# A change to a kernel

A Trainium2 kernel in raw Bass. Each change is traced through the code before it is run; then its result is given, and at the end why.

## The inputs

From the reference program:

~~~python
D_MODEL = 1024
BATCH = 1
SEQ = 512
DEPTH = 2
A_HEADS = 4
A_DK = 64
A_DV = 64
B_HEADS = 8
B_GROUPS = 2
B_HPG = B_HEADS // B_GROUPS
B_DH = 64
C_HEADS = 4
C_DH = 64
MIX_WIDTH = A_HEADS * A_DV + B_HEADS * B_DH + C_HEADS * C_DH
D_FF = 4 * D_MODEL
ROPE_THETA = 500000.0
ROT_DIM = B_DH // 4
EPS = 1e-6
NEG_BIG = -1e30
POS_BIG = 1e30
TINY = 1e-30
HGRN_CHUNK = 64
CMP_BLOCK = 32
CMP_STRIDE = 16
CMP_HIDDEN = 128
SEL_BLOCK = 64
SEL_TOPK = 16
WINDOW = 512
NSA_QBLOCK = 64
FOX_QBLOCK = 128
IN_SPLIT = (
    A_HEADS * A_DK, A_HEADS * A_DK, A_HEADS * A_DV, A_HEADS * A_DV,
    B_HEADS * B_DH,
    B_GROUPS * B_DH, B_GROUPS * B_DH,
    B_GROUPS * B_DH, B_GROUPS * B_DH,
    B_GROUPS * B_DH, B_GROUPS * B_DH,
    3 * B_HEADS,
    C_HEADS * C_DH, C_HEADS * C_DH, C_HEADS * C_DH, C_HEADS,
)
IN_WIDTH = sum(IN_SPLIT)
GRID_W = 64
Q_BLOCK = 128
A_HEAD_DIM = 64
A_ROT = A_HEAD_DIM // 4
A_Q = A_HEADS * 2 * A_HEAD_DIM
A_K = A_HEADS * 2 * A_HEAD_DIM
B_NOPE = 64
def setup_inputs(seed=0):
    out = dict(first_inputs(seed))
    for name, value in second_inputs(seed + 1).items():
        if name != "x":
            out[name + "_2"] = value
    return out
def setup_inputs(seed=0):
    import zlib
    import numpy as np
    out = dict(_drawn_inputs(seed))
    spreads = {}
    factors = {'hgrn_lb_logits': 2.873,
     'hgrn_onorm_g': 4.092,
     'nsa_qn_g': 8.0,
     'nsa_kn_g': 8.0,
     'nsa_cmp_pos': 5.445,
     'fox_qn_g': 5.579,
     'fox_kn_g': 6.067,
     'fox_fb': 27.41,
     'even_lam_q1_2': 7.242,
     'even_lam_k1_2': 8.0,
     'even_lam_q2_2': 8.0,
     'even_lam_k2_2': 6.391,
     'even_subln_g_2': 33.202,
     'even_q_norm_g_2': 8.0,
     'even_w_uq_2': 2.927,
     'even_kv_norm_g_2': 8.0,
     'odd_rel_bias_2': 43.86,
     'b_router_group_2': 6.918,
     'b_router_expert_2': 20.98}
    for name, (base, spread) in spreads.items():
        noise = np.random.default_rng([zlib.crc32(name.encode()), seed]).standard_normal(out[name].shape)
        drawn = base * np.exp(spread * noise) if base else spread * noise
        out[name] = jnp.asarray(drawn.astype(out[name].dtype))
    for name, factor in factors.items():
        out[name] = (out[name] * factor).astype(out[name].dtype)
    return out
~~~

## The kernel

This version passes the check below. Parts that the changes do not touch are left out, as marked.

~~~python
import math
from contextlib import ExitStack
import concourse.bass as bass
from concourse import mybir
F32 = mybir.dt.float32
U32 = mybir.dt.uint32
ALU = mybir.AluOpType
ACT = mybir.ActivationFunctionType
AX = mybir.AxisListType
ADD, SUB, MUL, MAX, MIN = ALU.add, ALU.subtract, ALU.mult, ALU.max, ALU.min
NEG = -1e30
TINY = 1e-30
S, D = 512, 1024
CAP = 128
NBLK = (S - CAP + 127) // 128
ROWS = CAP + 128 * NBLK
NE = 32
BIG = 1 << 20
OFF = {}
_o = 0
for _n, _w in (("ident", 128), ("mask", 512), ("utri", 128), ("ustr", 128), ("ones", 128), ("hm", 1024),
               ("rope", 64), ("ropec", 16), ("cmadd", 128), ("cmmul", 128), ("tokid", 8)):
    OFF[_n] = (_o, _w)
    _o += _w
NCONST = _o
def constants():
    import numpy as np
    c = np.zeros((128, NCONST), np.float32)
    def at(name):
        o, w = OFF[name]
        return c[:, o:o + w]
    p = np.arange(128)
    at("ident")[:] = np.eye(128)
    at("mask")[:] = np.where(np.arange(512)[None, :] - 384 <= p[:, None], 0.0, NEG)
    at("utri")[:] = (p[:, None] <= p[None, :])
    at("ustr")[:] = (p[:, None] < p[None, :])
    at("ones")[:] = 1.0
    hm = at("hm").reshape(128, 8, 128)
    hm[:, 0] = np.eye(128)
    for i in range(7):
        L = 1 << i
        s, t = p[:, None], p[None, :]
        hm[:, 1 + i] = (s // (2 * L) == t // (2 * L)) & (s // L % 2 == 0) & (t // L % 2 == 1)
    c[:, OFF["hm"][0]:OFF["hm"][0] + 1024] = hm.reshape(128, 1024)
    inv = np.float32(500000.0) ** (-np.arange(0, 16, 2, dtype=np.float32) / np.float32(16))
    ang = np.arange(S, dtype=np.float32)[:, None] * inv[None, :].astype(np.float32)
    r = np.stack([np.cos(ang), np.sin(ang)], 1).reshape(4, 128, 16).transpose(1, 0, 2)
# ... lines 48 to 61 left out
    return {"c_main": c, "c_rope2": np.ascontiguousarray(r2.reshape(128, 128).astype(np.float32)),
            "c_eio": np.tile(np.arange(32, dtype=np.float32)[None, :], (128, 1)),
            "c_big": np.full((ROWS, NE), BIG, np.uint32)}
class Sem:
    def __init__(self, handle):
        self.h, self.n = handle, 0
    def add(self, k):
        self.n += k
        return (self, self.n)
class Queue:
    def __init__(self, prog, name, chained):
        self.prog, self.name, self.chained = prog, name, chained
        self.sem = prog.sem("q_" + name)
        self.eng = {"pe": prog.nc.tensor, "dve": prog.nc.vector, "act": prog.nc.scalar,
                    "pool": prog.nc.gpsimd, "sp": prog.nc.sync}[name]
        self.seen = {}
    def wait(self, *deps):
        for sem, value in flat(deps):
            if self.seen.get(sem, 0) < value:
                self.seen[sem] = value
                self.eng.wait_ge(sem.h, value)
    def __call__(self, fn, *deps, chain=None):
        chain = self.chained if chain is None else chain
        self.wait(deps, self.last() if chain else ())
        tok = self.sem.add(1)
        fn(self.eng).then_inc(self.sem.h, 1)
        return tok
    def last(self):
        return (self.sem, self.sem.n)
    def dma(self, sem, fn, *deps):
        self.wait(deps)
        tok = sem.add(16)
        fn(self.eng).then_inc(sem.h, 16)
        return tok
def flat(x):
    if isinstance(x, tuple) and len(x) == 2 and isinstance(x[0], Sem):
        if x[1] > 0:
            yield x
        return
    for y in x:
        if y is not None:
            yield from flat(y)
class Ring:
    def __init__(self, bufs, free=()):
        self.bufs = bufs
        self.free = [free for _ in bufs]
        self.held = [False] * len(bufs)
        self.at = 0
    def take(self):
        for _ in self.bufs:
            i = self.at
            self.at = (self.at + 1) % len(self.bufs)
            if not self.held[i]:
                self.held[i] = True
                return i, self.bufs[i], self.free[i]
        raise RuntimeError("all held")
    def give(self, i, *toks):
        self.held[i] = False
        self.free[i] = toks
def run_lagged(units):
    live = []
    units = iter(units)
    more = True
    while more or live:
        if more:
            try:
                live.append(next(units))
            except StopIteration:
                more = False
        nxt = []
        for g in live:
            try:
                next(g)
                nxt.append(g)
            except StopIteration:
                pass
        live = nxt
class Program:
    def __init__(self, nc, ctx, A, out):
        self.nc, self.ctx, self.A, self.out = nc, ctx, A, out
        self.nsem = 0
        self.T = Queue(self, "pe", False)
        self.V = Queue(self, "dve", True)
        self.C = Queue(self, "act", True)
        self.G = Queue(self, "pool", True)
        self.Y = Queue(self, "sp", False)
        self.total = 52900
        self.mem = ctx.enter_context(nc.sbuf_tensor("mem", [128, self.total], F32))
        self.memu = ctx.enter_context(nc.sbuf_tensor("memu", [128, 160], U32))
        self.banks = Ring([ctx.enter_context(nc.psum_tensor(f"ps{i}", [128, 512], F32)) for i in range(8)])
        self.top = 0
    def sem(self, name):
        self.nsem += 1
        return Sem(self.ctx.enter_context(self.nc.semaphore(f"{name}_{self.nsem}")))
    def m(self, off, n, parts=128, p0=0):
        assert off + n <= self.total, (off, n)
        return self.mem[p0:p0 + parts, off:off + n]
    def alloc(self, n):
        o = self.top
        self.top += n
        assert self.top <= self.total, self.top
        return o
    def now(self):
        return (self.T.last(), self.V.last(), self.C.last(), self.G.last())
    def mm(self, out, pairs, *deps, start=True, stop=True, skip=False):
        def fn(e):
            n = len(pairs)
            for i, (a, b) in enumerate(pairs):
                r = e.matmul(out, a, b, start=(start and i == 0), stop=(stop and i == n - 1),
                             skip_group_check=skip)
            return r
        return self.T(fn, *deps)
    def tr(self, items, *deps):
        ident = self.ident
        def fn(e):
            for o, i in items:
                k = i.shape[0]
                r = e.transpose(o, i, ident[0:k, 0:k])
            return r
        return self.T(fn, *deps)
    def tt(self, out, a, b, op, *deps, q=None, **kw):
        return (q or self.V)(lambda e: e.tensor_tensor(out, a, b, op), *deps, **kw)
    def ts(self, out, a, s1, s2, op0, op1=None, *deps, q=None, **kw):
        if op1 is None:
            return (q or self.V)(lambda e: e.tensor_scalar(out, a, s1, None, op0), *deps, **kw)
        return (q or self.V)(lambda e: e.tensor_scalar(out, a, s1, s2, op0, op1), *deps, **kw)
    def stt(self, out, a, s, b, op0, op1, *deps, **kw):
        return self.V(lambda e: e.scalar_tensor_tensor(out, a, s, b, op0, op1), *deps, **kw)
    def act(self, out, a, f, *deps, chain=None, **kw):
        return self.C(lambda e: e.activation(out, a, f, **kw), *deps, chain=chain)
    def red(self, out, a, op, *deps, negate=False):
        return self.V(lambda e: e.tensor_reduce(out, a, AX.X, op, negate=negate), *deps)
    def rec(self, out, a, *deps):
        return self.V(lambda e: e.reciprocal(out, a), *deps)
    def rsqrt(self, x, scale, eps, *deps):
        a = self.ts(x, x, scale, eps, MUL, ADD, *deps)
        a = self.act(x, x, ACT.Sqrt, a)
        return self.rec(x, x, a)
    def copy(self, out, a, *deps, **kw):
        return self.V(lambda e: e.tensor_copy(out, a), *deps, **kw)
    def load(self, pairs, *deps, q=None, name="ld"):
        q = q or self.Y
        s = self.sem(name)
        for o, i in pairs:
            tok = q.dma(s, (lambda o, i: lambda e: e.dma_start(o, i))(o, i), *deps)
        return tok
    def wstart(self, chunks, slots):
        self.chunks, self.wnext, self.wuse = chunks, 0, 0
        self.wsem = {}
        self.wready = {}
        for s in slots:
            self.wissue(s, ())
    def wissue(self, slot, deps):
        if self.wnext >= len(self.chunks):
            return
        i = self.wnext
        self.wnext += 1
        if slot not in self.wsem:
            self.wsem[slot] = self.sem("w")
        for fn in self.chunks[i](self.m(slot, 4096)):
            tok = self.Y.dma(self.wsem[slot], fn, *deps)
        self.wready[i] = (slot, tok)
    def wtake(self):
        slot, tok = self.wready[self.wuse]
        self.wuse += 1
        return slot, self.m(slot, 4096), tok
    def wgive(self, slot, *deps, keep=True):
        if keep:
            self.wissue(slot, deps)
def dram_chunk(src, k, cols, parts=128):
    c0, n = cols
    def make(buf):
        dst = buf[0:parts, 0:k * n].rearrange("p (k n) -> p k n", k=k)
        s = src[:, c0:c0 + n].rearrange("(k p) n -> p k n", p=parts)
        return [lambda e: e.dma_start(dst, s)]
    return make
def bc(ap, axis, n):
    a = ap.unsqueeze(axis)
    sh = list(a.shape)
    sh[axis] = n
    return a.broadcast_to(sh)
def weight_chunks(A):
# ... lines 244 to 249 left out
        for which in range(2):
# ... lines 251 to 259 left out
    for c in range(0, 1952, 512):
        out.append(dram_chunk(w, 8, (c, min(512, 1952 - c))))
    def mla(buf):
        a = buf[:, 0:1536].rearrange("p (k n) -> p k n", k=2)
        return [lambda e: e.dma_start(a, A["even_w_uq_2"][0].rearrange("(k p) n -> p k n", p=128)),
                lambda e: e.dma_start(buf[:, 1536:2560], A["even_w_ukv_2"][0])]
    out.append(mla)
    for n in range(2):
# ... lines 268 to 275 left out
def moe(A, out, l):
    for e in range(NE):
        out.append(dram_chunk(A["w_gate_2"][l, e], 8, (0, 512)))
        out.append(dram_chunk(A["w_up_2"][l, e], 8, (0, 512)))
        out.append(dram_chunk(A["w_down_2"][l, e], 4, (0, 1024)))
def build(nc, A, out):
    ctx = ExitStack()
    with ctx:
        P = Program(nc, ctx, A, out)
        setup(P)
        for l in range(2):
            first_layer(P, l)
        for l in range(2):
            second_layer(P, l)
        finish(P)
def setup(P):
    A = P.A
    P.X = P.m(P.alloc(4096), 4096).rearrange("p (t n) -> p t n", t=4)
    P.HTo = P.alloc(4096)
    P.HT = P.m(P.HTo, 4096).rearrange("p (k n) -> p k n", k=8)
    P.slots = [P.alloc(4096) for _ in range(4)]
    co = P.alloc(NCONST)
    def const(name):
        o, w = OFF[name]
        return P.m(co + o, w)
    P.ident = const("ident")
    P.cmask, P.utri, P.ustr, P.ones = const("mask"), const("utri"), const("ustr"), const("ones")
    P.hm = const("hm").rearrange("p (l n) -> p l n", l=8)
    P.rope = const("rope").rearrange("p (t n) -> p t n", t=4)
    P.ropec = const("ropec")
    P.cmadd = const("cmadd").rearrange("p (t n) -> p t n", t=4)
    P.cmmul = const("cmmul").rearrange("p (t n) -> p t n", t=4)
    P.tokid = const("tokid")
    sm = P.alloc(1120)
    P.g = []
    n = 0
    def take(w):
        nonlocal n
        n += w
        return P.m(sm + n - w, w)
    pairs = [(P.m(co, NCONST), A["c_main"])]
    P.lg = take(4).rearrange("p (j l) -> p j l", j=2)
# ... lines 318 to 329 left out
    P.small = take(160)
    P.lbw = take(24)
    P.eps = take(4)
    assert n <= 1120
    xs = P.sem("x")
    for t in range(4):
        P.xload = P.Y.dma(xs, (lambda t: lambda e: e.dma_start(P.X[:, t, :], A["x"][0, 128 * t:128 * t + 128, :]))(t))
    P.cload = P.load(pairs)
    P.wstart(weight_chunks(A), P.slots)
    P.V(lambda e: e.memset(P.eps[:, 0:1], 0.0))
    P.L0 = P.top
    P.jA = P.m(P.L0, 0 + 512)
    P.V.wait(P.cload, P.xload)
    P.C.wait(P.cload, P.xload, P.V.last())
    P.T.wait(P.cload, P.xload)
    P.G.wait(P.cload, P.xload)
    w = P.lbw[:, 0:4].rearrange("p (j l) -> p j l", j=2)
    mx = P.lbw[:, 4:6]
    P.red(mx, P.lg, MAX)
    t = P.tt(w, P.lg, bc(mx, 2, 2), SUB)
    t = P.act(w, w, ACT.Exp, t)
    P.red(mx, w, ADD, t)
    P.rec(mx, mx)
    P.tt(w, w, bc(mx, 2, 2), MUL)
    P.lb = P.lbw[:, 8:12].rearrange("p (l j) -> p l j", l=2)
# ... lines 355 to 357 left out
    P.olb = P.lbw[:, 12:16].rearrange("p (l j) -> p l j", l=2)
    P.ts(P.olb, P.lb, -1.0, 1.0, MUL, ADD)
def transpose_x(P, scratch, norm=None, deps=()):
    done = []
    ring = Ring([P.m(scratch + 1024 * i, 1024) for i in range(2)], deps)
    for t in range(4):
        if norm is not None:
# ... lines 365 to 368 left out
            src = xn
            rd = P.act(xn, P.X[:, t, :], ACT.Copy, r, scale=ss)
        else:
            src, rd = P.X[:, t, :], P.V.last()
        for half in range(2):
            b, bank, bf = P.banks.take()
            v = bank[:, :].rearrange("p (k n) -> p k n", k=4)
            tk = P.tr([(v[:, k, :], src[:, 128 * (4 * half + k):128 * (4 * half + k) + 128]) for k in range(4)],
                      rd, bf)
            dst = P.HT[:, 4 * half:4 * half + 4, 128 * t:128 * t + 128]
            if norm is not None:
                e = P.tt(dst, v, bc(norm[:, 4 * half:4 * half + 4], 2, 128), MUL, tk, deps)
# ... lines 381 to 386 left out
    return done
def proj_tok(P, LT, lready, k, n, evac, wap, wtok, slot, keep=True, M=4):
    for t in range(M):
        b, bank, bf = P.banks.take()
        o = bank[:, 0:n]
        tk = P.mm(o, [(LT[:, kk, 128 * t:128 * t + 128], wap[:, kk, 0:n]) for kk in range(k)],
                  wtok, bf, lready)
        e = evac(t, o, tk)
        P.banks.give(b, e)
    if slot is not None:
        P.wgive(slot, tk, keep=keep)
    return tk
class Evac:
    def __init__(self, P):
        self.P, self.n = P, 0
    def __call__(self, out, a, *deps):
        self.n += 1
        if self.n % 2:
            return self.P.act(out, a, ACT.Copy, *deps, chain=False)
        return self.P.copy(out, a, *deps, chain=False)
def head_norm(P, x, n, d, gain, scratch, *deps):
    sq = scratch[:, 0:n * d].rearrange("p (n d) -> p n d", n=n)
    ss = P.small[:, 16:16 + n]
    P.tt(sq, x, x, MUL, *deps)
    P.red(ss, sq, ADD)
    P.rsqrt(ss, 1.0 / d, 1e-6)
    np_ = x.shape[0]
    P.tt(x, x, bc(ss, 2, d)[0:np_], MUL)
    return P.tt(x, x, bc(gain, 1, n)[0:np_], MUL)
def rope(P, x, n, half, cs, scratch, *deps):
    p = x.shape[0]
    a = scratch[0:p, 0:n * half].rearrange("p (n d) -> p n d", n=n)
# ... lines 419 to 428 left out
class Rings:
    def __init__(self, P, o, deps):
        def ring(n):
            nonlocal o
            r = Ring([P.m(o + 512 * i, 512) for i in range(n)], deps)
            o += 512 * n
            return r
        self.S, self.E, self.T, self.M = ring(3), ring(4), ring(3), ring(2)
        self.sc = 0
    SIZE = 12 * 512
def softmax_rows(P, R, qk, nk, mask, sums, negm, ready):
    b, bank, bf = P.banks.take()
# ... lines 441 to 455 left out
def turn_and_apply(P, R, ev, ei, eb, x, nk, vf, out, odeps, start, dv):
    n = nk // 128
    b, bank, bf = P.banks.take()
    tk = P.tr([(bank[:, 128 * i:128 * i + 128], eb[:, 128 * i:128 * i + 128]) for i in range(n)], x, bf)
    R.E.give(ei, tk)
    ti, tb, tf = R.T.take()
    c = ev(tb[:, 0:nk], bank[:, 0:nk], tk, tf)
    P.banks.give(b, c)
    yield None
    tk = P.mm(out, [(tb[:, 128 * i:128 * i + 128], vf(i)) for i in range(n)], c, odeps, start=start, skip=True)
    R.T.give(ti, tk)
    yield tk
def first_layer(P, l):
    A, g = P.A, P.g[l]
# ... lines 470 to 472 left out
    PJ = P.m(PJo, 4 * 2588).rearrange("p (t n) -> p t n", t=4)
    MIXo = PJo + 4 * 2588
    MIX = P.m(MIXo, 4096).rearrange("p (t n) -> p t n", t=4)
    W = MIXo + 4096
# ... lines 477 to 481 left out
    slot, buf, wt = P.wtake()
# ... lines 483 to 485 left out
        b, bank, bf = P.banks.take()
# ... lines 487 to 506 left out
        slot, buf, wt = P.wtake()
        w = buf[:, 0:8 * n].rearrange("p (k n) -> p k n", k=8)
        def evac(t, o, tk, c0=c0, n=n):
            r = ev(PJ[:, t, c0:c0 + n], o, tk, ph)
            pjt.append(r)
            return r
# ... lines 513 to 521 left out
    AT = P.m(base, 16384).rearrange("p (k n) -> p k n", k=32)
    R2 = Ring([P.m(W + 2048 + 512 * i, 512) for i in range(3)], ph)
    at = []
    for c in range(8):
        slot, buf, wt = P.wtake()
# ... lines 527 to 537 left out
    for n in range(2):
        acc = [P.banks.take() for _ in range(4)]
        for kq in range(4):
# ... lines 541 to 548 left out
            P.wgive(slot, tk)
def mix_out(P, MIX, evac, keep=True):
    ph = P.now()
    done = []
    for t in range(4):
        for half in range(2):
# ... lines 555 to 566 left out
        slot, buf, wt = P.wtake()
        w = buf.rearrange("p (k n) -> p k n", k=8)
        proj_tok(P, P.HT, done, 8, 512, lambda t, o, tk: evac(t, n, o, tk), w, wt, slot, keep=keep)
def hgrn(P, l, PJ, MIX, hg, pjt, W):
# ... lines 571 to 578 left out
    AR = Ring([P.m(scratch_o + 512 * i, 512) for i in range(3)], P.now())
    used = ()
    def pv(h, items, c, last):
        b, bank, bf = acc[h // 2]
        def fn(e):
            for i, (a, s, t) in enumerate(items):
                o = bank[:, (h % 2) * 256 + 64 * t:(h % 2) * 256 + 64 * t + 64]
                r = e.matmul(o, a, PJ[:, s, 64 * h:64 * h + 64], start=(first[h // 2] and i == 0),
                             stop=(last and i == len(items) - 1), skip_group_check=True)
            return r
        st = first[h // 2]
        def fn2(e, st=st):
            for i, (a, s, t) in enumerate(items):
                o = bank[:, (h % 2) * 256 + 64 * t:(h % 2) * 256 + 64 * t + 64]
                r = e.matmul(o, a, PJ[:, s, 64 * h:64 * h + 64], start=(st and i == 0), stop=True,
                             skip_group_check=True)
            return r
# ... lines 596 to 600 left out
        b, bank, bf = P.banks.take()
        ai, ab, af = AR.take()
        if lev < 8:
            def fn(e):
                for t in range(4):
                    s = slice(128 * t, 128 * t + 128)
                    r = e.matmul(bank[:, s], k[rows, j, s], q[rows, j, s], start=True, stop=True)
                return r
# ... lines 609 to 614 left out
            def fn(e):
                for i, (s, t) in enumerate(((0, 1), (2, 3))):
                    r = e.matmul(bank[:, 128 * i:128 * i + 128], k[rows, j, 128 * s:128 * s + 128],
                                 q[rows, j, 128 * t:128 * t + 128], start=True, stop=True)
                return r
# ... lines 620 to 624 left out
            def fn(e):
                for s in range(2):
                    r = e.matmul(bank[:, 256 * s:256 * s + 256], k[rows, j, 128 * s:128 * s + 128],
                                 q[rows, j, 256:512], start=True, stop=True)
                return r
# ... lines 630 to 638 left out
    def all_units():
# ... lines 640 to 642 left out
        for lev in range(1, 10):
            L = 1 << (lev - 1)
# ... lines 645 to 658 left out
    O = P.m(W, 1024)
# ... lines 660 to 665 left out
    G = P.m(W + 2048, 1024).rearrange("p (t n) -> p t n", t=4)
# ... lines 667 to 673 left out
def nsa(P, l, PJ, MIX, W):
# ... lines 675 to 677 left out
    R = Rings(P, W, ph)
    o = W + Rings.SIZE
    QT = P.m(o, 2048).rearrange("p (i n) -> p i n", i=4)
    KT = P.m(o + 2048, 1024).rearrange("p (i n) -> p i n", i=2)
    TG = P.m(o + 3072, 1024, parts=64).rearrange("p (g n) -> p g n", g=2)
# ... lines 683 to 692 left out
        b, bank, bf = P.banks.take()
# ... lines 694 to 720 left out
    KC = P.m(H0 + 512, 32)
    VB = [P.m(H0 + 544 + 256 * i, 256) for i in range(2)]
# ... lines 723 to 725 left out
    for which in range(2):
        pl = P.load([(pr, P.A["nsa_cmp_pos"][l, which])], P.now())
        b, bank, bf = P.banks.take()
# ... lines 729 to 737 left out
        slot, buf, wt = P.wtake()
        w1 = buf[0:64, :].rearrange("p (l n) -> p l n", l=32)
        b, bank, bf = P.banks.take()
# ... lines 741 to 759 left out
            def fn(e, bank=bank):
                for gg in range(2):
                    r = e.matmul(bank[0:31, 64 * gg:64 * gg + 64], hv[:, gg, 0:31], w2[:, 0, :], start=True, stop=True)
                return r
# ... lines 764 to 783 left out
            def fn(e, bank=bank):
                for gg in range(2):
                    r = e.matmul(bank[:, 64 * gg:64 * gg + 64], hr[:, gg].rearrange("p i n -> p (i n)"), w2[:, 1, :],
                                 start=True, stop=True)
                return r
# ... lines 789 to 795 left out
    SUM = P.m(H0 + 1600, 192)
    TMP = P.m(H0 + 1792, 512)
    def units():
        for t in range(4):
            st = {}
            yield cmp_unit(t, st)
            for kind in range(2):
                yield from (att(t, kind, i, st) for i in range(8))
            yield fin(t, st)
# ... lines 805 to 813 left out
            def fn(e):
                for h in range(4):
                    rows = slice(64 * gg, 64 * gg + 64)
                    r = e.matmul(v[:, h, 0:31], QT[rows, h, 128 * t:128 * t + 128], KC[rows, 0:31],
                                 start=True, stop=True)
                return r
# ... lines 820 to 831 left out
        b, bank, bf = P.banks.take()
# ... lines 833 to 838 left out
        b, bank, bf = P.banks.take()
        def fn(e):
            for gg in range(2):
                r = e.matmul(bank[:, 256 * gg:256 * gg + 256], tb[:, 128 * gg:128 * gg + 128], VB[gg],
                             start=True, stop=True)
            return r
# ... lines 845 to 882 left out
def fox(P, l, PJ, MIX, W):
# ... lines 884 to 886 left out
    R = Rings(P, W, ph)
    o = W + Rings.SIZE
    QT = P.m(o, 1024).rearrange("p (i n) -> p i n", i=2)
    KT = P.m(o + 1024, 1024).rearrange("p (i n) -> p i n", i=2)
    NC = P.m(P.HTo, 2048).rearrange("p (h n) -> p h n", h=4)
# ... lines 892 to 896 left out
        b, bank, bf = P.banks.take()
# ... lines 898 to 915 left out
    b, bank, bf = P.banks.take()
    cq = P.m(H0 + 32, 16)
    def fn(e):
        for t in range(4):
            for j in range(t + 1):
                r = e.matmul(bank[:, 4 * t:4 * t + 4], P.utri if j == t else P.ones, lv[:, j, :],
                             start=(j == 0), stop=(j == t))
        return r
# ... lines 924 to 929 left out
        b, bank, bf = P.banks.take()
        def fn(e, bank=bank):
            for t in range(4):
                for j in range(t + 1):
                    r = e.matmul(bank[:, 128 * t:128 * t + 128], lb[:, 128 * j:128 * j + 128],
                                 P.utri if j == t else P.ones, start=(j == 0), stop=(j == t))
            return r
# ... lines 937 to 940 left out
    SUM = P.m(H0 + 576, 64)
    def units():
        for t in range(4):
            st = {}
            for h in range(4):
                yield att(t, h, st)
            yield fin(t, st)
# ... lines 948 to 967 left out
    def fin(t, st):
        yield
        yield
        yield
        r = SUM[:, 4 * (t % 2):4 * (t % 2) + 4]
        P.rec(r, r, st["tk"], P.C.last())
        ob = st["o"]
        e = P.tt(MIX[:, t, 768:1024].rearrange("p (h d) -> p h d", h=4),
                 ob[1][:, 0:256].rearrange("p (h d) -> p h d", h=4), bc(r, 2, 64), MUL)
        P.banks.give(ob[0], e)
    run_lagged(units())
def layer_norm(P, t, gb, bb, deps, junk):
    x = P.X[:, t, :]
    s = P.small[:, 40 + 4 * t:44 + 4 * t]
    P.red(s[:, 0:1], x, ADD, deps)
    r = P.ts(s[:, 0:1], s[:, 0:1], -1.0 / D, None, MUL)
    a = P.act(x, x, ACT.Identity, r, bias=s[:, 0:1])
    a = P.act(junk, x, ACT.Square, accum_out=s[:, 1:2])
    P.rsqrt(s[:, 1:2], 1.0 / D, 1e-5, a)
    P.ts(x, x, s[:, 1:2], None, MUL)
    P.tt(x, x, gb, MUL)
    return P.tt(x, x, bb, ADD)
def ln_all(P, l, names, o):
    ph = P.now()
    gb, bb = P.m(o, 1024), P.m(o + 1024, 1024)
    junk = P.m(o + 2048, 1024)
    ld = P.load([(gb, P.A[names[0]][l].partition_broadcast(128)), (bb, P.A[names[1]][l].partition_broadcast(128))], ph)
    for t in range(4):
        layer_norm(P, t, gb, bb, (ld, ph), junk)
def second_layer(P, l):
# ... lines 998 to 1001 left out
    if l == 0:
        MIX = even_mixer(P)
    else:
        MIX = odd_mixer(P)
# ... lines 1006 to 1009 left out
def even_mixer(P):
    A = P.A
# ... lines 1012 to 1015 left out
    QKV = P.m(o, 6144).rearrange("p (t n) -> p t n", t=4)
    LC = P.m(o + 6144, 1664).rearrange("p (t n) -> p t n", t=4)
    MIX = P.m(o + 7808, 4096).rearrange("p (t n) -> p t n", t=4)
    ro = o + 11904
    R = Rings(P, ro, ph)
    w0 = ro + Rings.SIZE
    for c in range(4):
        slot, buf, wt = P.wtake()
# ... lines 1024 to 1028 left out
    QT = P.m(w0, 2048).rearrange("p (i n) -> p i n", i=4)
    KT = P.m(w0 + 2048, 2048).rearrange("p (i n) -> p i n", i=4)
    HB = P.HTo
# ... lines 1032 to 1055 left out
        for q, dst, scale in ((0, QT, 0.125), (1, KT, 1.0)):
# ... lines 1057 to 1063 left out
    SUM = P.m(HB + 1416, 64)
    obs = {}
    def units():
        for t in range(4):
            for h in range(4):
                yield att(t, h)
            yield fin(t)
# ... lines 1071 to 1092 left out
    def fin(t):
        yield
        yield
        yield
        ob = obs[t]
        dst = MIX[:, t, 0:512]
        e = P.copy(dst, ob[1][:, :], ob[3], ph)
        P.banks.give(ob[0], e)
        head_norm(P, dst.rearrange("p (h d) -> p h d", h=4), 4, 128, sg, sc)
    run_lagged(units())
    ph = P.now()
    slot, buf, wt = P.wtake()
    wuq = buf[:, 0:1536].rearrange("p (k n) -> p k n", k=2)
    wukv = buf[:, 1536:2560]
    UQ = P.m(o, 3072).rearrange("p (t n) -> p t n", t=4)
    QT2o = o + 3072
    QT2 = P.m(QT2o, 2048, parts=96).rearrange("p (i n) -> p i n", i=4)
    UKV = P.m(w0, 4096).rearrange("p (t n) -> p t n", t=4)
    KT2 = P.m(P.HTo + 2048, 2048, parts=96).rearrange("p (i n) -> p i n", i=4)
    kf = P.m(o + 5120, 384)
    for t in range(4):
# ... lines 1114 to 1116 left out
        b, bank, bf = P.banks.take()
        tk = P.tr([(bank[:, 128 * i:128 * i + 128], LC[:, t, 128 * i:128 * i + 128]) for i in range(3)], r, bf)
        LT = P.m(ro, 384)
# ... lines 1120 to 1132 left out
    scale = (96.0) ** -0.5
    for hg in range(2):
        R = Rings(P, ro, P.now())
        for t in range(4):
            ph = P.now()
            kv = kf.rearrange("p (h d) -> p h d", h=4)
            uk = UKV[:, t, 512 * hg:512 * hg + 512].rearrange("p (h d) -> p h d", h=4)
            P.copy(kv[:, :, 0:64], uk[:, :, 0:64], ph)
            r = P.copy(kv[:, :, 64:96], bc(LC[:, t, 384:416], 1, 4))
            for q in range(2):
                b, bank, bf = P.banks.take()
# ... lines 1144 to 1146 left out
                e = P.act((QT2, KT2)[q][:, :, 128 * t:128 * t + 128],
                          bank[0:96, :].rearrange("p (i n) -> p i n", i=4), ACT.Copy, tk, ph,
                          scale=(scale, 1.0)[q])
                P.banks.give(b, e)
        ready = P.now()
        ob2 = {}
        def att2(t, i):
# ... lines 1154 to 1166 left out
        def fin2(t):
            yield
            yield
            yield
            ob = ob2[t]
            r = SUM[:, 4 * (t % 2):4 * (t % 2) + 4]
            P.rec(r, r, ob[3], P.C.last())
            c0 = 512 + 256 * hg
            e = P.tt(MIX[:, t, c0:c0 + 256].rearrange("p (h d) -> p h d", h=4),
                     ob[1][:, 0:256].rearrange("p (h d) -> p h d", h=4), bc(r, 2, 64), MUL)
            P.banks.give(ob[0], e)
        def units2():
            for t in range(4):
                for i in range(4):
                    yield att2(t, i)
                yield fin2(t)
        run_lagged(units2())
    return MIX
def odd_mixer(P):
    A = P.A
    ev = Evac(P)
    o = P.L0
    ph = P.now()
    hd = transpose_x(P, 0, None, ph)
    QKV = P.m(o, 12288).rearrange("p (t n) -> p t n", t=4)
    ro = o + 12288
    R = Rings(P, ro, ph)
    w0 = ro + Rings.SIZE
    TB = Ring([P.m(w0 + 896 * i, 896) for i in range(2)], ph)
    QK = Ring([P.m(P.HTo + 1024 * i, 1024) for i in range(3)])
    SUM = P.m(P.HTo + 3072, 128)
    for c in range(6):
        slot, buf, wt = P.wtake()
        w = buf.rearrange("p (k n) -> p k n", k=8)
        proj_tok(P, P.HT, hd, 8, 512, lambda t, ps, tk: ev(QKV[:, t, 512 * c:512 * c + 512], ps, tk, ph), w, wt, slot)
    ready = P.now()
    rel = A["rel"]
    rsem = [P.sem("rel") for _ in range(2)]
    qkt, tbt = {}, {}
    def load_bias(h):
        i, tb, f = TB.take()
        P.Y.dma(rsem[i], lambda e: e.dma_start(tb[0:64, :], rel[h, :, 1:15, :].rearrange("c j n -> c (j n)")), f, ready)
        tk = P.Y.dma(rsem[i], lambda e: e.dma_start(tb[64:128, :], rel[h, :, 0:14, :].rearrange("c j n -> c (j n)")), f)
        tbt[h] = (i, tb, tk)
    def prep(hp):
        qi, qb, qf = QK.take()
        toks = []
        for q in range(2):
            b, bank, bf = P.banks.take()
            tk = P.tr([(bank[:, 128 * t:128 * t + 128],
                        QKV[:, t, 1024 * q + 128 * hp:1024 * q + 128 * hp + 128]) for t in range(4)], ready, bf)
            e = P.act(qb[:, 512 * q:512 * q + 512], bank[:, :], ACT.Copy, tk, qf, scale=(0.125, 1.0)[q], chain=False)
            P.banks.give(b, e)
            toks.append(e)
        qkt[hp] = (qi, qb, toks)
        yield
    load_bias(0)
    def units():
        yield prep(0)
        for hp in range(8):
            if hp < 7:
                yield prep(hp + 1)
            for hh in range(2):
                if 2 * hp + hh + 1 < 16:
                    load_bias(2 * hp + hh + 1)
                st = {}
                for t in range(4):
                    yield att(hp, hh, t, st)
                yield fin(hp, hh, st)
# ... lines 1236 to 1257 left out
    def fin(hp, hh, st):
        h = 2 * hp + hh
        yield
        yield
        yield
        r = SUM[:, 4 * (h % 2):4 * (h % 2) + 4]
        P.rec(r, r, st["tk"], P.C.last())
        ob = st["o"]
        e = P.tt(QKV[:, :, 64 * h:64 * h + 64], ob[1][:, 0:256].rearrange("p (t d) -> p t d", t=4),
                 bc(r, 2, 64), MUL)
        P.banks.give(ob[0], e)
    run_lagged(units())
    return QKV
def experts(P, l):
    A = P.A
    o = P.L0
    ph = P.now()
    hd = transpose_x(P, 0, None, ph)
    xs = P.sem("xd")
    for t in range(4):
        xd = P.Y.dma(xs, (lambda t: lambda e: e.dma_start(P.xd[128 * t:128 * t + 128, :], P.X[:, t, :]))(t), ph)
    ini = P.load([(P.tab[l][:, :], A["c_big"])])
    wr = P.m(o, 288).rearrange("p (k n) -> p k n", k=8)
    rb = P.m(o + 288, 36)
# ... lines 1282 to 1287 left out
    b, bank, bf = P.banks.take()
    def fn(e):
        for t in range(4):
            for k in range(8):
                r = e.matmul(bank[:, 36 * t:36 * t + 36], P.HT[:, k, 128 * t:128 * t + 128], wr[:, k, :],
                             start=(k == 0), stop=(k == 7))
        return r
# ... lines 1295 to 1306 left out
    sc1 = P.m(o + 940, 8)
    i8 = P.memu[:, 128:136]
    P.V(lambda e: e.memset(gp, -3e38), hd)
    for t in range(4):
        P.copy(gp[:, 0:4], lg[:, t, 0:4])
        P.V(lambda e: e.max(m8, gp))
        P.V(lambda e: e.max_index(i8, m8, gp))
        P.copy(idf, i8)
        P.ts(goh, ei[:, 0:4], idf[:, 0:1], None, ALU.is_equal)
        nm = P.ts(sc1[:, 0:1], m8[:, 0:1], -1.0, None, MUL)
        x = P.act(ex[:, 0:4], lg[:, t, 0:4], ACT.Exp, nm, bias=sc1[:, 0:1], accum_out=sc1[:, 1:2])
        mv = ml[:, 0:32].rearrange("p (g n) -> p g n", g=4)
        P.tt(mv, lg[:, t, 4:36].rearrange("p (g n) -> p g n", g=4), bc(goh, 2, 8), MUL)
# ... lines 1320 to 1322 left out
        P.V(lambda e: e.max_index(i8, m8, ml[:, 0:32]))
        P.copy(idf, i8)
        for k in range(2):
            P.ts(oh[:, k, t, :], ei, idf[:, k:k + 1], None, ALU.is_equal)
        y = P.tt(sc1[:, 2:3], m8[:, 1:2], m8[:, 0:1], SUB)
        y = P.act(sc1[:, 3:4], sc1[:, 2:3], ACT.Exp, y)
        P.ts(sc1[:, 4:5], sc1[:, 3:4], 1.0, None, ADD, None, y, x)
        P.tt(sc1[:, 4:5], sc1[:, 4:5], sc1[:, 1:2], MUL)
        P.rec(gt[:, t, 0:1], sc1[:, 4:5])
        P.tt(gt[:, t, 1:2], gt[:, t, 0:1], sc1[:, 3:4], MUL)
    ohs = P.m(o + 1000, 128).rearrange("p (t n) -> p t n", t=4)
    r = P.tt(ohs, oh[:, 0], oh[:, 1], ADD)
    b, bank, bf = P.banks.take()
    def fn(e):
        for t in range(4):
            for j in range(t + 1):
                r = e.matmul(bank[:, 32 * t:32 * t + 32], P.ustr if j == t else P.ones, ohs[:, j, :],
                             start=(j == 0), stop=(j == t))
        for j in range(4):
            r = e.matmul(bank[:, 128:160], P.ones, ohs[:, j, :], start=(j == 0), stop=(j == 3))
        return r
    tk = P.T(fn, r, bf)
    rk = P.m(o + 1130, 160)
    e = P.copy(rk, bank[:, 0:160], tk)
    P.banks.give(b, e)
    P.ts(rk[:, 0:128], rk[:, 0:128], 32.0, None, MUL)
    P.tt(rk[:, 0:128].rearrange("p (t n) -> p t n", t=4), rk[:, 0:128].rearrange("p (t n) -> p t n", t=4),
         bc(ei, 1, 4), ADD)
    du = P.memu[:, 136:144]
    tu = P.memu[:, 144:152]
    for k in range(2):
        P.tt(oh[:, k], oh[:, k], rk[:, 0:128].rearrange("p (t n) -> p t n", t=4), MUL)
        P.red(idf.rearrange("p (t k) -> p t k", t=4)[:, :, k], oh[:, k], ADD)
    P.copy(tu, P.tokid)
    d = P.copy(du, idf)
    cnt = P.memu[0:1, 152:153]
    mc = P.m(o + 1290, 1)
    P.red(mc, rk[:, 128:160], MAX)
    P.cnt_ready = P.copy(P.memu[:, 152:153], mc)
    ss = P.sem("scat")
    for t in range(4):
        for k in range(2):
            i = 2 * t + k
            sct = P.G.dma(ss, (lambda i: lambda e: e.indirect_dma_start(
                P.tab[l].rearrange("r (e u) -> (r e) u", u=1), bass.IndirectOffsetOnAxis(du[:, i:i + 1], 0),
                tu[:, i:i + 1], None))(i), d, ini)
    IDX = P.memu[:, 0:64].rearrange("p (a e) -> p a e", a=2)
    il = P.load([(IDX[0:CAP, 0, :], P.tab[l][0:CAP, :])], sct, P.now())
    hx = P.V(lambda e: e.tensor_single_scalar(IDX[0:CAP, 1, :], IDX[0:CAP, 0, :], 1, ALU.logical_shift_right), il)
    o1 = o + 1300
    XG = Ring([P.m(o1 + 1024 * i, 1024) for i in range(2)])
    XT = Ring([P.m(o1 + 2048 + 8 * CAP * i, 8 * CAP) for i in range(2)])
    HD = Ring([P.m(o1 + 4096 + 512 * i, 512) for i in range(2)])
    SG = Ring([P.m(o1 + 5120 + 512 * i, 512) for i in range(2)])
    YY = Ring([P.m(o1 + 6144 + 1024 * i, 1024) for i in range(2)])
    xtra = []
    e0 = o1 + 8192
    while e0 + 4096 <= P.total:
        xtra.append(e0)
        P.wissue(e0, (ph,))
        e0 += 4096
    gsem = [P.sem("gx") for _ in range(2)]
    ysem = [P.sem("ys") for _ in range(2)]
    z = [P.V((lambda b_: lambda e: e.memset(b_, 0.0))(b_), ph) for b_ in XG.bufs]
    ev = Evac(P)
    gath = {}
    ytok = []
    def gather(e_):
        gi, gb, gf = XG.take()
        tk = P.G.dma(gsem[gi], lambda e: e.indirect_dma_start(
            gb[0:CAP, :], None, P.xd[:, :], bass.IndirectOffsetOnAxis(IDX[0:CAP, 1, e_:e_ + 1], 0),
            bounds_check=S - 1, oob_is_err=False), gf, hx, xd, z)
        gath[e_] = (gi, gb, tk)
    def turn(e_):
        gi, gb, gtk = gath[e_]
        xi, xb, xf = XT.take()
        xv = xb.rearrange("p (k n) -> p k n", k=8)
        cs = []
        for half in range(2):
            b, bank, bf = P.banks.take()
            v = bank[:, 0:4 * CAP].rearrange("p (k n) -> p k n", k=4)
            tk = P.tr([(v[:, k, :], gb[0:CAP, 128 * (4 * half + k):128 * (4 * half + k) + 128]) for k in range(4)],
                      gtk, bf)
            c = ev(xv[:, 4 * half:4 * half + 4, :], v, tk, xf)
            P.banks.give(b, c)
            cs.append(c)
        XG.give(gi, tk)
        return xi, xv, cs
    gather(0)
    gather(1)
    nxt = turn(0)
    ngive = P.wnext + 0
    def up(e_, cur):
        xi, xv, cs = cur
        outs = []
        for _ in range(2):
            slot, buf, wt = P.wtake()
            w = buf.rearrange("p (k n) -> p k n", k=8)
            b, bank, bf = P.banks.take()
            def fn(e, bank=bank, w=w):
                for c in range(4):
                    for k in range(8):
                        r = e.matmul(bank[:, CAP * c:CAP * c + CAP], w[:, k, 128 * c:128 * c + 128], xv[:, k, :],
                                     start=(k == 0), stop=(k == 7))
                return r
# ... lines 1428 to 1431 left out
        (b0, g_, t0), (b1, u_, t1) = outs
        si, sb, sf = SG.take()
        n = 4 * CAP
        x = P.act(sb[:, 0:n], g_[:, 0:n], ACT.Exp, t0, sf, scale=-1.0, chain=False)
        P.ts(sb[:, 0:n], sb[:, 0:n], 1.0, None, ADD, None, x)
        P.rec(sb[:, 0:n], sb[:, 0:n])
        x = P.tt(sb[:, 0:n], sb[:, 0:n], g_[:, 0:n], MUL)
        P.banks.give(b0, x)
        hi, hb, hf = HD.take()
        x = P.tt(hb[:, 0:n], sb[:, 0:n], u_[:, 0:n], MUL, t1, hf)
        P.banks.give(b1, x)
        SG.give(si, x)
        return hi, hb, x
    def down(e_, hi, hb, x):
        slot, buf, wt = P.wtake()
        w = buf.rearrange("p (k n) -> p k n", k=4)
        yi, yb, yf = YY.take()
        es = []
        for n in range(2):
            b, bank, bf = P.banks.take()
            tk = P.mm(bank[0:CAP, :], [(hb[:, CAP * k:CAP * k + CAP], w[:, k, 512 * n:512 * n + 512]) for k in range(4)],
                      wt, bf, x)
            c = ev(yb[0:CAP, 512 * n:512 * n + 512], bank[0:CAP, :], tk, yf)
            P.banks.give(b, c)
            es.append(c)
        give(slot, tk)
        HD.give(hi, tk)
        y = P.G.dma(ysem[yi], lambda e: e.indirect_dma_start(
            P.yd[:, :], bass.IndirectOffsetOnAxis(IDX[0:CAP, 0, e_:e_ + 1], 0), yb[0:CAP, :], None,
            bounds_check=2 * S - 1, oob_is_err=False), es)
        YY.give(yi, y)
        ytok.append(y)
    def give(slot, tk):
        P.wgive(slot, tk, keep=slot not in xtra or P.wnext < P.wuse_end)
    P.wuse_end = P.wuse + 3 * NE
    for e_ in range(NE):
        cur = nxt
        hdn = up(e_, cur)
        if e_ + 1 < NE:
            nxt = turn(e_ + 1)
        if e_ + 2 < NE:
            gather(e_ + 2)
        down(e_, *hdn)
    P.extra_done = ytok[-2:]
    overflow(P, l)
    ph = P.now()
    YB = P.m(o, 8192).rearrange("p (t k n) -> p t k n", t=4, k=2)
    P.idle_extra = None
    yl = P.load([(YB[:, t], P.yd[256 * t:256 * t + 256, :].rearrange("(p k) n -> p k n", k=2)) for t in range(4)],
                ytok, ph)
    alpha = 4 ** 0.25
    for t in range(4):
        x = P.X[:, t, :]
        P.ts(x, x, alpha, None, MUL, None, yl, ph)
        for k in range(2):
            P.stt(x, YB[:, t, k, :], gt[:, t, k:k + 1], x, MUL, ADD)
def overflow(P, l):
    pass
def finish(P):
    s = P.sem("out")
    ph = P.now()
    for t in range(4):
        tk = P.Y.dma(s, (lambda t: lambda e: e.dma_start(P.out[0, 128 * t:128 * t + 128, :], P.X[:, t, :]))(t), ph)
    P.Y.wait(tk)
_INS = ['x', 'norm1_g', 'w_in', 'hgrn_lb_logits', 'hgrn_onorm_g', 'nsa_qn_g', 'nsa_kn_g', 'nsa_cmp_pos', 'nsa_cmp_w1',
        'nsa_cmp_w2', 'fox_qn_g', 'fox_kn_g', 'fox_fb', 'w_o', 'norm2_g', 'w_up', 'w_down', 'even_w_in_2',
        'even_lam_q1_2', 'even_lam_k1_2', 'even_lam_q2_2', 'even_lam_k2_2', 'even_subln_g_2', 'even_q_norm_g_2',
        'even_w_uq_2', 'even_kv_norm_g_2', 'even_w_ukv_2', 'even_w_o_2', 'odd_w_qkv_2',
        'odd_w_o_2', 'ln1_g_2', 'ln1_b_2', 'ln2_g_2', 'ln2_b_2', 'w_router_group_2', 'b_router_group_2',
        'w_router_expert_2', 'b_router_expert_2', 'w_gate_2', 'w_up_2', 'w_down_2']
def kernel(**inputs):
    import numpy as np
    import concourse.bacc as bacc
    from concourse.bass_utils import run_bass_kernel_spmd
    nc = bacc.Bacc("TRN2", target_bir_lowering=False, num_devices=1)
    data = {n: np.ascontiguousarray(inputs[n]) for n in _INS}
    data.update(constants())
    for n in ("norm1_g", "norm2_g"):
        data[n] = np.ascontiguousarray(data[n].reshape(2, 8, 128).transpose(0, 2, 1))
    data["hgrn_lb_logits"] = np.ascontiguousarray(data["hgrn_lb_logits"].reshape(2, 2, 128).transpose(2, 1, 0).reshape(128, 4))
    rb = np.asarray(inputs["odd_rel_bias_2"])[0]
    rel = np.full((16, 64, 15, 64), NEG, np.float32)
    for c in range(64):
        c0 = min(max(c - 8, 0), 48)
        rel[:, c, :, c0:c0 + 16] = rb[:, :, c0 - c + 15:c0 - c + 31]
    data["rel"] = rel
    arrays, A = {}, {}
    for n, a in data.items():
        arrays[f"in_{n}"] = a
        A[n] = nc.dram_tensor(f"in_{n}", a.shape, mybir.dt.from_np(a.dtype), kind="ExternalInput").ap()
    out = nc.dram_tensor("out_0", (1, S, D), F32, kind="ExternalOutput").ap()
    scr = {"xd": nc.dram_tensor("xd", (S, D), F32, kind="Internal").ap(),
           "yd": nc.dram_tensor("yd", (2 * S, D), F32, kind="Internal").ap(),
           "tab": [nc.dram_tensor(f"tab{i}", (ROWS, NE), U32, kind="Internal").ap() for i in range(2)]}
    Program.xd, Program.yd, Program.tab = scr["xd"], scr["yd"], scr["tab"]
    build(nc, A, out)
    r = run_bass_kernel_spmd(nc, [arrays], core_ids=[0])
    return r.results[0]["out_0"]
~~~

## The check

Each version is built for the chip and then run in the instruction-level simulator with its race detector on. The run must end, and the outputs must be finite and agree with the reference within bounds. A version can fail by a data race, a semaphore race, a deadlock, NaN or inf, wrong values, a read of memory that it has not written, or a refusal by the build. The simulator fills memory that was never written with NaN and refuses most reads of bytes that still belong to an earlier tile.

## Change 1, to the kernel above

~~~diff
--- before.py
+++ after.py
@@ -11,7 +11,7 @@
 NEG = -1e30
 TINY = 1e-30
 S, D = 512, 1024
-CAP = 128
+CAP = 64
 NBLK = (S - CAP + 127) // 128
 ROWS = CAP + 128 * NBLK
 NE = 32
@@ -149,6 +149,8 @@
         self.mem = ctx.enter_context(nc.sbuf_tensor("mem", [128, self.total], F32))
         self.memu = ctx.enter_context(nc.sbuf_tensor("memu", [128, 160], U32))
         self.banks = Ring([ctx.enter_context(nc.psum_tensor(f"ps{i}", [128, 512], F32)) for i in range(8)])
+        self.osem = {n: ctx.enter_context(nc.semaphore("over_" + n)) for n in
+                     ("idx", "w", "row", "gath", "turn", "xt", "up", "sig", "v", "down", "y", "out")}
         self.top = 0
     def sem(self, name):
         self.nsem += 1
@@ -1358,6 +1360,7 @@
     cnt = P.memu[0:1, 152:153]
     mc = P.m(o + 1290, 1)
     P.red(mc, rk[:, 128:160], MAX)
+    P.copy(P.memu[:, 64:96], rk[:, 128:160])
     P.cnt_ready = P.copy(P.memu[:, 152:153], mc)
     ss = P.sem("scat")
     for t in range(4):
@@ -1473,7 +1476,9 @@
             gather(e_ + 2)
         down(e_, *hdn)
     P.extra_done = ytok[-2:]
-    overflow(P, l)
+    for q in (P.T, P.V, P.C, P.G, P.Y):
+        q.wait(P.now(), ytok[-2:])
+    overflow(P, l, IDX, xtra, XG.bufs[0], P.m(o1 + 2048, 1024), HD.bufs[0], SG.bufs[0], YY.bufs[0])
     ph = P.now()
     YB = P.m(o, 8192).rearrange("p (t k n) -> p t k n", t=4, k=2)
     P.idle_extra = None
@@ -1485,8 +1490,88 @@
         P.ts(x, x, alpha, None, MUL, None, yl, ph)
         for k in range(2):
             P.stt(x, YB[:, t, k, :], gt[:, t, k:k + 1], x, MUL, ADD)
-def overflow(P, l):
-    pass
+def overflow(P, l, IDX, xtra, XGb, XTb, HDb, SGb, YYb):
+    nc, A = P.nc, P.A
+    nc.all_engine_barrier()
+    for q in (P.T, P.V, P.C, P.G, P.Y):
+        q.wait(P.cnt_ready)
+    nc.all_engine_barrier()
+    most = nc.values_load(P.memu[0:1, 152:153], min_val=0, max_val=512)
+    with nc.If(most > CAP):
+        with nc.Fori(0, NE) as e_:
+            have = nc.values_load(P.memu[0:1, 64:64 + NE][:, bass.ds(e_, 1)], min_val=0, max_val=512)
+            with nc.If(have > CAP):
+                with nc.Fori(0, NBLK) as r_:
+                    with nc.If(have > r_ * 128 + CAP):
+                        overflow_block(P, l, e_, r_, xtra, XGb, XTb, HDb, SGb, YYb)
+def overflow_block(P, l, e_, r_, slots, XGb, XTb, HDb, SGb, YYb):
+    nc, A = P.nc, P.A
+    T, V, C, G, Y = nc.tensor, nc.vector, nc.scalar, nc.gpsimd, nc.sync
+    s = P.osem
+    wg, wu, wd = (P.m(x, 4096) for x in slots[0:3])
+    oi, ox = P.memu[:, 153:154], P.memu[:, 154:155]
+    nc.all_engine_barrier()
+    Y.dma_start(oi, P.tab[l][bass.ds(r_ * 128 + CAP, 128), bass.ds(e_, 1)],
+                allow_slow_non_contiguous=True).then_inc(s["idx"], 16)
+    for buf, name, k in ((wg, "w_gate_2", 8), (wu, "w_up_2", 8), (wd, "w_down_2", 4)):
+        Y.dma_start(buf.rearrange("p (k n) -> p k n", k=k),
+                    A[name][l][bass.ds(e_, 1)].rearrange("o (k p) n -> p (o k) n", p=128)).then_inc(s["w"], 16)
+    V.wait_ge(s["idx"], 16)
+    V.tensor_single_scalar(ox, oi, 1, ALU.logical_shift_right).then_inc(s["row"], 1)
+    V.memset(XGb, 0.0).then_inc(s["row"], 1)
+    G.wait_ge(s["row"], 2)
+    G.indirect_dma_start(XGb, None, P.xd[:, :], bass.IndirectOffsetOnAxis(ox, 0),
+                         bounds_check=S - 1, oob_is_err=False).then_inc(s["gath"], 16)
+    T.wait_ge(s["gath"], 16)
+    T.wait_ge(s["w"], 48)
+    xv = XTb.rearrange("p (k n) -> p k n", k=8)
+    bk = [b for b in P.banks.bufs[0:6]]
+    for half in range(2):
+        for k in range(4):
+            t = T.transpose(bk[half][:, 128 * k:128 * k + 128],
+                            XGb[:, 128 * (4 * half + k):128 * (4 * half + k) + 128], P.ident)
+        t.then_inc(s["turn"], 1)
+    for half in range(2):
+        V.wait_ge(s["turn"], half + 1)
+        V.tensor_copy(xv[:, 4 * half:4 * half + 4, :],
+                      bk[half][:, :].rearrange("p (k n) -> p k n", k=4)).then_inc(s["xt"], 1)
+    T.wait_ge(s["xt"], 2)
+    for buf, bank in ((wg, bk[2]), (wu, bk[3])):
+        w = buf.rearrange("p (k n) -> p k n", k=8)
+        for c in range(4):
+            for k in range(8):
+                t = T.matmul(bank[:, 128 * c:128 * c + 128], w[:, k, 128 * c:128 * c + 128], xv[:, k, :],
+                             start=(k == 0), stop=(k == 7))
+        t.then_inc(s["up"], 1)
+    C.wait_ge(s["up"], 1)
+    C.activation(SGb, bk[2][:, :], ACT.Exp, scale=-1.0).then_inc(s["sig"], 1)
+    V.wait_ge(s["sig"], 1)
+    V.tensor_scalar(SGb, SGb, 1.0, None, ADD).then_inc(s["v"], 1)
+    V.wait_ge(s["v"], 1)
+    V.reciprocal(SGb, SGb).then_inc(s["v"], 1)
+    V.wait_ge(s["v"], 2)
+    V.tensor_tensor(SGb, SGb, bk[2][:, :], MUL).then_inc(s["v"], 1)
+    V.wait_ge(s["v"], 3)
+    V.wait_ge(s["up"], 2)
+    V.tensor_tensor(HDb, SGb, bk[3][:, :], MUL).then_inc(s["v"], 1)
+    T.wait_ge(s["v"], 4)
+    w = wd.rearrange("p (k n) -> p k n", k=4)
+    for n in range(2):
+        for k in range(4):
+            t = T.matmul(bk[4 + n][:, :], HDb[:, 128 * k:128 * k + 128], w[:, k, 512 * n:512 * n + 512],
+                         start=(k == 0), stop=(k == 3))
+        t.then_inc(s["down"], 1)
+    for n in range(2):
+        V.wait_ge(s["down"], n + 1)
+        V.tensor_copy(YYb[:, 512 * n:512 * n + 512], bk[4 + n][:, :]).then_inc(s["y"], 1)
+    G.wait_ge(s["y"], 2)
+    G.indirect_dma_start(P.yd[:, :], bass.IndirectOffsetOnAxis(oi, 0), YYb, None,
+                         bounds_check=2 * S - 1, oob_is_err=False).then_inc(s["out"], 16)
+    G.wait_ge(s["out"], 16)
+    nc.all_engine_barrier()
+    for h in s.values():
+        G.sem_clear(h)
+    nc.all_engine_barrier()
 def finish(P):
     s = P.sem("out")
     ph = P.now()
~~~

### Trace

1. Hunks in order.
- `CAP` 128→64: alters `NBLK`, `ROWS`, `c_big`, `tab`, and slices of `IDX`, XG, XT, HD, SG, YY and banks.
- `P.osem`: twelve new semaphores.
- `P.copy(P.memu[:, 64:96], rk[:, 128:160])`: per-expert counts into unsigned columns.
- Five queues wait on `P.now()` and `ytok[-2:]`; `overflow` gets buffers.
- `overflow`: barriers, register loads, nested runtime branches and loops.
- `overflow_block`: memu columns 153 and 154, three weight slots, banks 0–5, raw semaphores cleared at the end.

2. Constants. `NBLK = (512-64+127)//128` = 575//128 = 4, and `ROWS` = 64+512 = 576. Block r reads rows 64+128r to 191+128r; r=0 gives 64..191, r=1 gives 192..319, r=3 gives 448..575, the last table row. Scatter addresses are 32·rank+e with rank at most 511, so they stay inside. `ini` loads all 576 rows, so untouched entries hold `BIG`.

3. Main path at 64. Is some 128 left behind?
- `turn`: `gb[0:64, 128 columns]` transposes to [128,64]; `tr` uses `ident[0:64, 0:64]`; four outputs fill 256 columns. `xb` is 512 wide, viewed as 8×64.
- `up`: four output groups of 64 columns, each finishing its eight k steps before the next starts. That order matters because `start` clears the bank's bits; nothing is left half summed.
- `down`: stationary `hb[:, 64k:64k+64]`, output `bank[0:64, :]`, 512 columns, one bank.
- `il` fills partitions 0..63 of `IDX`, and all later reads use `0:CAP`. The shapes agree.

4. Count columns. `IDX` takes 0:64, counts 64:96, `i8` 128:136, `du` 136:144, `tu` 144:152, count 152, `oi` 153, `ox` 154, below 160. `rk[:, 128:160]` comes from the ones matmul, so partition 0 holds each total. The multiply by 32 touches only columns 0:128. V is chained, so the count copy completes before `P.cnt_ready`; every queue waits on `P.cnt_ready` before `values_load`.

5. Weight slots. Constants sum to 2392, so `L0` = 4096+4096+16384+2392+1120 = 28088; `o1` = 29388; `e0` = 37580. Slots begin at 37580, 41676 and 45772; the last ends at 49868, and a fourth would end at 53964 > 52900. Hence `slots[0:3]` has exactly three. Could one hold a prefetched later chunk? `keep=slot not in xtra or P.wnext < P.wuse_end` permits an extra slot only an index below the expert end. Those chunks are all consumed by the loop, and the T wait in the queue loop covers their reads. Part of `up`'s give is left out, so its exact call is not used further.

6. Other buffers. `P.m(o1 + 2048, 1024)` spans the two XT buffers of 512, ending at o1+3072, below HD at o1+4096. XG, HD, SG and YY bufs are 1024, 512, 512, 1024 wide, matching the full 128-row block. The last YY reads are the two `ytok` entries, one per `ysem`, and each queue waits on both. All banks were last read by V or C, also waited.

7. First block: loads. Y adds 16 to `idx` and three times 16 to `w`. V waits 16 on `idx`, T waits the complete 48. The Trainium skill's DMA page says only the full count shows that data landed; waiting on the sum of all three satisfies that, unlike an intermediate count. Weight views are [128,8,512] or [128,4,1024] on both sides.

8. Gather. V writes `ox` and zeroes XGb, adding 1 twice; `G.wait_ge(s["row"], 2)` orders both before the indirect DMA. Invalid rows give `BIG>>1` = 524288 > 511 and are skipped, leaving zeros, so no NaN enters. `T.wait_ge(s["gath"], 16)` closes the read of XGb.

9. Matmul chain. Transposes put four blocks in bank 0, add `turn`, then bank 1. V copies bank 0 after 1, while T touches bank 1, and bank 1 after 2. `T.wait_ge(s["xt"], 2)` precedes the gate in bank 2 and up in bank 3. C reads bank 2 after `up` 1. V waits `sig` before touching SGb, and that also puts its bank 2 read after C's. Same-engine reuse is guarded: `v` 1 before reciprocal, 2 before the multiply, 3 plus `up` 2 before HDb. T waits `v` 4. Banks 4 and 5 are read after `down` 1 and 2.
DVE reads at most one PSUM operand per instruction, as the Trainium skill's PSUM page requires; Pool touches none.

10. Output and clear. G waits `y` 2, scatters by `oi`, waits `out` 16. `oi` is visible to G through V's `row`. `BIG` exceeds 1023, so padding rows write nothing. Valid destinations are the token-choice ids. Then barrier, clears by G, barrier. Every wait precedes the first barrier and every next increment follows the second. Does any increment remain outstanding? `idx` was waited by V, `w` and `gath` by T, `out` by G, all compute ones by a consumer. Trip two begins from zero, a middle trip and trip 4 likewise, with the same thresholds.

11. Control flow. For have=65 only r=0 runs (65 > 64, not > 192); for 512, r=3 runs (512 > 448). All engines load the same values and take the same branch, so barriers meet. `P.osem` counts are outside `Sem.n`, and no queue token changes inside the branch, so later waits remain valid.

12. After the branch. Can `YB` load before a block's scatter? `yl` is issued by Y after the closing barrier, which follows G's `out` wait. In layer 1, V rewrites memu 64:96 and 152. C, T and Y carry later work on which V depends. G's final register load from layer 0 has no barrier printed after it, and the code in that stretch is partly in omitted lines (second_layer, odd_mixer). Whether this register read is ordered or tracked cannot be settled here; the Trainium skill does not say. It remains a residual doubt, not a shown race.

13. Weighing. Shapes, bounds, semaphore totals and bank handovers close. The riskiest new access is the raw block's reuse of an extra weight slot and XG buffer; the queue waits on `P.now()` and `ytok[-2:]`, then the opening barrier, close it. Remaining risks are builder treatment of dynamic slices and Pool's late register load. The forecast is a pass.

Verdict before the run: it passes the check (chance of passing: 69 in 100).

### Result

The version failed with a semaphore race.

~~~text
SemaphoreRace: Pool (I-16800) drains, which waits for semaphore $108 over_gath to reach 32, the software DGE's count for the DMAs it queued on it, but the semaphore is at 16 after being decremented or cleared without a dma_reset: on hardware Pool is still waiting (dma_reset the semaphore before clearing it).
~~~

## Trying a fix

The message says that a drain on Pool expects over_gath at 32 but finds 16. Pool's software DGE keeps its own count of the DMAs queued on a semaphore. The first `overflow_block` trip queues the gather into `XGb`, for 16. After the barrier the added `G.sem_clear(h)` zeroes the semaphore, but not that count. The second trip queues another gather: the count is 32, while the semaphore climbs from 0 only to 16. `G.wait_ge(s["out"], 16)` and the other fixed thresholds still pass on every trip, and the drain does not. The repair has to reset the DGE's count together with the semaphore. over_out has the same slip, from the scatter to `P.yd`. over_idx and over_w are incremented by DMAs issued from `nc.sync`, so no software count belongs to them. Dropping the clears instead would break the thresholds.

~~~diff
--- before.py
+++ after.py
@@ -1570,4 +1570,6 @@
     G.wait_ge(s["out"], 16)
     nc.all_engine_barrier()
+    for n in ("gath", "out"):
+        G.dma_reset(range(s[n].num, s[n].num + 1))
     for h in s.values():
         G.sem_clear(h)
~~~

Both resets run on Pool after `G.wait_ge(s["out"], 16)`, T's wait on over_gath and the barrier, so no DMA is outstanding on either semaphore, and they precede the clears. Each trip then starts with the count and the semaphore both at zero, and all thresholds stay valid. The main new risk is the form of the reset's argument, a range of one semaphore number. A later fault in the dynamic branch, hidden so far, is also possible. Chance of passing: 68 in 100.

The patched version failed with a data race.

~~~text
RaceCondition: Single-core race (core 0)
WRITE(memu) without proper synchronization with prior op READ(memu) which is Pool_sequencer instruction #503, but this WRITE is only synchronized with Pool_sequencer instructions through #479.
Prior Instruction I-16592 :  PL TensorLoad out=[R[Pool_tmp_load_memu_16585]] in=[dt.uint32@memu_set:R[Pool_tmp_16590][[160, 1], [1, 1]], dt.uint32@memu_set:R[Pool_tpb_base_hi][[160, 1], [1, 1]]] 
Current Instruction I-19443 : DVE TensorCopy wait:S[q_dve_2]>=2350 out=[dt.uint32@memu_set+64:[[160, 128], [1, 32]]] in=[dt.float32@mem_set+29346:[[52900, 128], [1, 32]]]  update:S[q_dve_2]++1
~~~

### A second try, on top of the first

The run shows the first fault gone: the count kept for over_gath is reset, and a second one that it hid now shows. The current instruction is V's copy of `rk[:, 128:160]` into `memu` columns 64 to 95 (source offset 29346 = `o` 28088 + 1130 + 128). The prior one is a register load of `memu` by Pool's sequencer, as `have` does in `overflow`. A barrier stands only inside `overflow_block`, so the loads for experts after the last block, or with no block, have none behind them. DVE is synchronized only through #479 and the load is #503, so layer 1's copy could overwrite counts still being read. The load of `most` from column 152 has the same gap when no block runs. One barrier after the outer branch orders all engines' loads before every later write of `memu`, with or without a block.

~~~diff
--- before.py
+++ after.py
@@ -1505,4 +1505,5 @@
                     with nc.If(have > r_ * 128 + CAP):
                         overflow_block(P, l, e_, r_, xtra, XGb, XTb, HDb, SGb, YYb)
+    nc.all_engine_barrier()
 def overflow_block(P, l, e_, r_, slots, XGb, XTb, HDb, SGb, YYb):
     nc, A = P.nc, P.A
~~~

The barrier stands outside every runtime branch and loop, so all five engines meet it exactly once per layer, after their last `values_load`. Layer 1's writes of columns 64 to 95 and 152 come after it. It uses no buffer, no bank and none of the queues' counts, so later waits are unchanged. The risk left is in what the race hid: layer 1's own branch, and the numerical comparison, which no run has reached yet. Chance of passing: 82 in 100.

The patched version passed the check.

The run confirms both patches together under the check; it was not run on a chip. No run had the barrier alone. The patch cures both faults. Try 2's "A barrier stands only inside `overflow_block`" is false: `overflow` has two more, but both precede the load of `most`, so its gap stands. The printed code shows no other place to mend.

## Why change 1 failed

The deciding rule comes from the first message: the software DGE's count for a semaphore outlives a plain clear. The Trainium skill's DMA page says that DMAs issued from GpSimd are software DGE. Before the change the printed code cleared no semaphore, so the two could not part.

The second fault has its own rule, from the race message. A `values_load` is a read of `memu` by an engine's sequencer, and a later write of those bytes by another engine must be ordered after it. V's chain orders V's instructions among themselves, and the queue loop's waits on `P.now()` and `ytok[-2:]` stand before the loads. Before the change no `values_load` stood in the printed code, so there was no such read for a write to race with.

By the first message a chip would be harmed: "on hardware Pool is still waiting". That comes from the message alone, and it was not tried on a chip.

The trace in hindsight. Step 10 went wrong. It wrote "Trip two begins from zero, a middle trip and trip 4 likewise, with the same thresholds", which holds for the semaphore's value and for the explicit `wait_ge` lines only. It assumed that nothing else remembers past increments.

The printed code showed the contrast: everywhere else a semaphore is only raised, since `Sem.add` does `self.n += k` and each wait uses the growing total. `G.sem_clear(h)` is the only clear in the printed code, inside loops that repeat it, with Pool DMAs on two of the cleared semaphores. That called for asking what the DMA queue itself counts.

Step 13's "semaphore totals ... close" repeats the error, and its list of riskiest places omits the clear.

Step 12's doubt was the second fault, which showed once the first was gone. It saw Pool's late register load, the missing barrier and V's rewrite of `memu` in layer 1, and then left the matter as "not a shown race". With no printed line to order the read before the write, it should have weighed more in the forecast. The patched version supplies that order. The recounted sums in steps 2, 5 and 11 are right.

To carry over. When a change clears or decrements a semaphore that Pool-issued DMAs increment, check that the software DGE's own count is reset as well, with `dma_reset` first; a loop that reuses the semaphore is one such case. Matching waits after the clear do not show that the two counts agree. Treat a register load as a read too: find what orders each later write of its bytes after it, on the path that skips the branch as well.
